# A change to a kernel

A Trainium2 kernel in raw Bass. Each change is traced through the code before it is run; then its result is given, and at the end why.

## The inputs

From the reference program:

~~~python
D_MODEL = 1024
BATCH = 1
SEQ = 512
DEPTH = 1
DEC_BATCH = 8
DEC_SEQ = 1
PAST_LEN = 4096
PAGE_SIZE = 128
N_META = 16
MLA_HEADS = 8
Q_LORA = 384
KV_LORA = 256
NOPE_DIM = 64
ROPE_DIM = 32
V_DIM = 64
ROPE_THETA = 10000.0
Q_BLOCK = 128
RET_HEADS = 4
RET_DK = 128
RET_DV = 128
RET_CHUNK = 128
D_FF = 2816
CONV_W = 3
LN_EPS = 1e-5
RMS_EPS = 1e-6
ALPHA = (2 * DEPTH) ** 0.25
BETA = (8 * DEPTH) ** -0.25
IN_SIZES = (Q_LORA, KV_LORA, ROPE_DIM, RET_HEADS * RET_DK, RET_HEADS * RET_DK, RET_HEADS * RET_DV, RET_HEADS * RET_DV, D_MODEL, D_MODEL)
N_IN = Q_LORA + KV_LORA + ROPE_DIM + 2 * RET_HEADS * RET_DK + 2 * RET_HEADS * RET_DV + 2 * D_MODEL
kernel_name = 'mla_retention_convffn_hybrid_step'
~~~

The reference program's inputs, by name, type and shape:

~~~text
x_prompt: float32 [1, 512, 1024]
x_sample: float32 [8, 1, 1024]
cache_kv_latent: float32 [1, 320, 128, 256]
cache_k_rope: float32 [1, 320, 128, 32]
state_retention: float32 [1, 8, 4, 128, 128]
state_ffn_conv: float32 [1, 8, 2, 2816]
page_table: int32 [8, 32]
meta_tokens: float32 [16, 1024]
ln0_g: float32 [1024]
ln0_b: float32 [1024]
w_in: float32 [1, 1024, 4768]
q_norm_g: float32 [1, 384]
kv_norm_g: float32 [1, 256]
w_uq: float32 [1, 384, 8, 96]
w_uk: float32 [1, 256, 8, 64]
w_uv: float32 [1, 256, 8, 64]
ret_gn_g: float32 [1, 512]
w_attn_out: float32 [1, 512, 1024]
w_ret_out: float32 [1, 512, 1024]
w_o: float32 [1, 1024, 1024]
ln1_g: float32 [1, 1024]
ln1_b: float32 [1, 1024]
w_ffn_in: float32 [1, 1024, 5632]
conv_w: float32 [1, 3, 2816]
conv_b: float32 [1, 2816]
w_ffn_out: float32 [1, 2816, 1024]
ln2_g: float32 [1, 1024]
ln2_b: float32 [1, 1024]
~~~

## The kernel

This version passes the check below. Parts that the changes do not touch are left out, as marked.

~~~python
from contextlib import ExitStack, contextmanager
import numpy as np
import concourse.bass as bass
from concourse import mybir
ALU = mybir.AluOpType
ACT = mybir.ActivationFunctionType
F32 = mybir.dt.float32
F32R = mybir.dt.float32r
I32 = mybir.dt.int32
AX = mybir.AxisListType.X
P = 128
D = 1024
KT = D // P
SEQ, META, DEC = 512, 16, 8
COLS = DEC + META + SEQ
HALF = COLS // 2
# ... lines 17 to 26 left out
RH, RD = 4, 128
DFF = 2816
FT = DFF // P
# ... lines 30 to 39 left out
SLOT_W = 256
# ... lines 41 to 94 left out
class Count:
    def __init__(self, sem, step=1, start=0):
        self.sem, self.step, self.n, self.term, self.inside = sem, step, start, 0, False
    def add(self, k=1):
        assert not k or not Count.looping or self.inside, f"not declared in the loop: {self.sem}"
        self.n += k
    def after(self, k=1):
        self.add(k)
        assert self.n > 0, f"a wait against zero: {self.sem}"
        return self.term + self.n * self.step
# ... lines 105 to 118 left out
        c.term, c.inside = 0, False
def build(nc, ins, outs):
    ctx = ExitStack()
    with ctx:
# ... lines 123 to 134 left out
        XH = fixed("x_hi", [P, KT, COLS], F32R)
        XL = fixed("x_lo", [P, KT, COLS], F32R)
        RAW = fixed("w_raw", [P, 2, 8, SLOT_W])
        WH = fixed("w_hi", [P, 2, 8, SLOT_W], F32R)
        WL = fixed("w_lo", [P, 2, 8, SLOT_W], F32R)
# ... lines 140 to 149 left out
        CV = fixed("conv_T", [P, 88])
# ... lines 151 to 246 left out
        PS = ctx.enter_context(nc.psum_tensor("PS", [P, 8, 512], F32))
        def pair(p, lo=0, hi=P):
            return PS[lo:hi, 2 * p:2 * p + 2, 0:HALF]
# ... lines 250 to 253 left out
        def two(ap):
            return ap.rearrange("p (a b) -> p a b", a=2)
        def head_space(hh, lo, n, rows=P):
# ... lines 257 to 261 left out
        s_free = [sem(f"psum_free{p}") for p in range(4)]
        s_fa = [sem(f"psum_full_for_act{p}") for p in range(4)]
# ... lines 264 to 266 left out
        s_whi, s_wsplit, s_done = sem("weights_hi"), sem("weights_split"), sem("slot_done")
# ... lines 268 to 292 left out
        S = sems
# ... lines 294 to 305 left out
        N_MERGE = N_GATE + 8
# ... lines 307 to 338 left out
        def place(n, nk=8):
            if N_MERGE <= n < N_MERGE + 4 and nk == 4:
                k0 = 4 * ((n - N_MERGE) % 2)
# ... lines 342 to 360 left out
        def _(sp):
# ... lines 362 to 365 left out
            def slot(par, parts, first=False):
                if not first:
                    sp.wait_ge(raw_free.sem, raw_free.after())
                for dst, src in parts:
                    sp.dma_start(dst, src).then_inc(s_win[par], 16)
# ... lines 371 to 383 left out
            sp.dma_start(RR[:], consts["ret_rope"].ap()).then_inc(c2, 16)
# ... lines 385 to 435 left out
            def store(dst, src):
                sp.dma_start(dst, src).then_inc(S["out_stored"], 16)
# ... lines 438 to 445 left out
            sp.wait_ge(s_free[3], 6)
# ... lines 447 to 560 left out
        def _(act):
# ... lines 562 to 566 left out
            def hi(n, nk=8, first=False):
# ... lines 568 to 572 left out
                nc.scalar.activation(WH[:, at_, ks], RAW[:, at_, ks], ACT.Copy).then_inc(s_whi, 1)
# ... lines 574 to 593 left out
            def scaled(dst, k):
                return nc.scalar.activation(dst, PS[:, 4 + k // 2, 256 * (k % 2):256 * (k % 2) + 256], ACT.Identity,
                                            scale=LN0[:, k:k + 1], bias=LN0[:, KT + k:KT + k + 1])
            def scaled_hi(ks, cols):
                for k in ks:
                    last = scaled(XH[:, k, cols], k)
# ... lines 600 to 612 left out
            nc.scalar.activation(XH[:, :, 0:T0], XS[:, :, 0:T0], ACT.Copy).then_inc(S["first_hi"], 1)
# ... lines 614 to 628 left out
            k_feat, q_feat, head_done = Count(S["k_feat"]), Count(S["q_feat"]), Count(S["head_done"])
            def swap(scale):
                for lo in (0, 64):
                    ins_ = nc.scalar.activation(two(SW[lo:lo + 64, :]), pair(0, 64 - lo, 128 - lo), ACT.Copy,
                                                scale=scale)
                ins_.then_inc(S["swap_ready"], 1)
            def centred():
                act.wait_ge(fa[2].sem, fa[2].after())
                nc.scalar.activation(two(OC[:]), pair(2), ACT.Copy)
                nc.scalar.activation(two(OSQ[:]), pair(2), ACT.Square).then_inc(S["sq_ready"], 1)
            def deviation():
                act.wait_ge(fa[3].sem, fa[3].after())
                nc.scalar.activation(two(ORS[:]), pair(3), ACT.Sqrt, bias=EPS[:, 0:1]).then_inc(S["sd_ready"], 1)
# ... lines 642 to 645 left out
            def ret_head(prev, n_next):
                if prev:
                    hi(1)
                act.wait_ge(fa[0].sem, fa[0].after())
                if prev:
                    act.wait_ge(q_feat.sem, q_feat.after())
                swap(RD ** -0.5)
                if prev:
                    sample_rows_back()
                act.wait_ge(done.sem, done.after())
                nc.scalar.activation(two(RV[:]), pair(1), ACT.Copy).then_inc(s_free[1], 1)
                if prev:
# ... lines 658 to 660 left out
                act.wait_ge(k_feat.sem, k_feat.after())
# ... lines 662 to 664 left out
                if prev:
                    act.wait_ge(head_done.sem, head_done.after())
                nc.scalar.activation(two(RG[:]), pair(1), ACT.Silu).then_inc(S["g_ready"], 1)
            ret_head(False, 2)
            with loop(act, RH - 1, {landed[0]: 2, landed[1]: 2, reuse: 2, done: 2, fa[0]: 2, fa[2]: 1, fa[3]: 1,
                                    q_feat: 1, k_feat: 1, head_done: 1, sample_rows: 1}):
                ret_head(True, 2)
            kr = Count(S["kr_landed"], 16)
            act.wait_ge(kr.sem, kr.after(2))
            hi(N_LAT + 1)
            act.wait_ge(fa[0].sem, fa[0].after())
            nc.scalar.activation(two(QN[:, 0, :]), pair(0), ACT.Copy).then_inc(s_free[0], 1)
            sample_rows_back()
            act.wait_ge(done.sem, done.after())
# ... lines 679 to 690 stand in the diff
            hi(N_GATE)
            act.wait_ge(fa[2].sem, fa[2].after())
            nc.scalar.activation(two(RIN[:]), pair(2), ACT.Sqrt, bias=EPS[:, 1:2], scale=1.0 / QL
                                 ).then_inc(S["lat_sd"], 1)
            act.wait_ge(fa[0].sem, fa[0].after())
# ... lines 696 to 702 stand in the diff
            nc.scalar.activation(two(QSQ[:, 2, :]), pair(1), ACT.Sqrt, bias=EPS[:, 1:2], scale=1.0 / KVL
                                 ).then_inc(S["lat_sd"], 1)
            act.wait_ge(head_done.sem, head_done.after())
            act.wait_ge(S["x_tok_stored"], 16)
            gate_full = Count(S["gate_full"])
            stored = [Count(S[f"gate_stored{j}"], 16) for j in range(2)]
# ... lines 709 to 711 left out
            def gate(g, p, full=False):
                s, m, half = g // 4, (g // 2) % 2, g % 2
# ... lines 714 to 719 left out
                if full and half == 0:
                    nc.scalar.activation(SG[:, s, m, 0:DEC], PS[:, 0, 0:DEC], ACT.Tanh, scale=0.5)
                    ins_ = nc.scalar.activation(SG[:, s, m, DEC:HALF - DEAD], PS[:, 0, DEC + DEAD:HALF], ACT.Tanh, scale=0.5)
                elif full:
                    ins_ = nc.scalar.activation(SG[:, s, m, HALF - DEAD:], PS[:, 1, 0:HALF], ACT.Tanh, scale=0.5)
                else:
                    ins_ = nc.scalar.activation(SG[:, s, m, half * LHALF:(half + 1) * LHALF], PS[:, half, 0:LHALF],
                                                ACT.Tanh, scale=0.5)
                ins_.then_inc(S[f"gate_free{half}"], 1)
# ... lines 729 to 748 left out
            def hi_quarter(n, q):
# ... lines 750 to 753 left out
                last = nc.scalar.activation(WH[:, par, k], RAW[:, par, k], ACT.Copy)
                if q == 3:
                    last.then_inc(s_whi, 1)
            turn_free = Count(S["gate_free1"], start=1)
            def gate_pair(p, first=False):
                if first:
                    gate(0, p, True)
                    for x in (XH, XL):
# ... lines 762 to 850 left out
            def merged_hi(jj):
                act.wait_ge(m_added.sem, m_added.after())
                nc.scalar.activation(MH[:, 2 * jj:2 * jj + 2, :], GWA[:], ACT.Copy, scale=0.5).then_inc(S["m_hi"], 1)
# ... lines 854 to 894 left out
            def conv_start(m, f):
# ... lines 896 to 904 left out
                nc.scalar.activation(css(f), PS[:, 2 * m, 0:DEC].rearrange("p (k r) -> p k r", k=2),
                                     ACT.Copy).then_inc(s_free[m], 1)
                act.wait_ge(chain.sem, chain.after(0))
                nc.scalar.activation(ACC[:, m, DEC:], AB[:, m, 0:LMETA + SEQ], ACT.Identity,
                                     scale=CV[:, bass.ds(f, 1)], bias=CV[:, bass.ds(f + 3 * FT, 1)])
# ... lines 910 to 1014 left out
        def _(dve):
            chain = Count(S["dve_own_order"])
            whi = Count(s_whi)
# ... lines 1018 to 1020 left out
            def lo(n, nk=8):
                at_, ks = place(n, nk)
                dve.wait_ge(whi.sem, whi.after())
                V.tensor_tensor(WL[:, at_, ks], RAW[:, at_, ks], WH[:, at_, ks].bitcast(F32), ALU.subtract
                                ).then_inc(s_wsplit, 1)
            def lo_quarter(n, q):
# ... lines 1027 to 1029 left out
                last = V.tensor_tensor(WL[:, par, k], RAW[:, par, k], WH[:, par, k].bitcast(F32), ALU.subtract)
# ... lines 1031 to 1045 left out
            def x_norm(t):
# ... lines 1047 to 1050 left out
                V.tensor_scalar(XK[0:r, t, :], XK[0:r, t, :], MV[0:r, t, 0:1], RSV[0:r, t:t + 1], ALU.subtract, ALU.mult
                                ).then_inc(S["x_normed"], 1)
            def feat(ks, t0, t1):
# ... lines 1054 to 1058 left out
                for k in ks:
                    src = PS[:, 4 + k // 2, 256 * (k % 2):256 * (k % 2) + 256] if t0 else PS[:, 2, T0 * k:T0 * (k + 1)]
                    last = V.tensor_scalar(XS[:, k, cols], src, LN0[:, k:k + 1], LN0[:, KT + k:KT + k + 1], ALU.mult, ALU.add)
                last.then_inc(S["x_feat_dve"], 1)
            def feat_lo(k0, cols, hi_made):
                dve.wait_ge(S["first_hi"], hi_made)
                V.tensor_tensor(XL[:, k0:k0 + 4, cols], XS[:, k0:k0 + 4, cols], XH[:, k0:k0 + 4, cols].bitcast(F32),
                                ALU.subtract).then_inc(S["x_split"], 1)
# ... lines 1067 to 1074 left out
            lo(0)
# ... lines 1076 to 1087 left out
            feat(range(4, KT), 3, 4)
            dve.wait_ge(S["x_feat_dve"], 3)
            feat_lo(4, COL_B, 7)
            dve.wait_ge(S["x_feat"], 2)
            feat_lo(0, COL_B, 9)
            vt = Count(S["vectors_T_ready"])
# ... lines 1094 to 1100 stand in the diff
            c2 = Count(S["consts2_landed"], 16)
            dve.wait_ge(c2.sem, c2.after(8))
            def rotate(dst, scale, s_out):
                dve.wait_ge(swap_ready.sem, swap_ready.after())
# ... lines 1105 to 1110 stand in the diff
            C_KD, C_KD0, C_G1, C_GP = (2 * P + T0 + j for j in range(4))
            def outputs_back(h):
                dve.wait_ge(fd[3].sem, fd[3].after())
                V.tensor_copy(OT[:, DEC:T0], PS[:, 7, DEC:T0])
                V.tensor_copy(OT[:, T0:], PS[:, 6, :])
                dve.wait_ge(fd[2].sem, fd[2].after())
                dve.wait_ge(state_landed.sem, state_landed.after())
                V.scalar_tensor_tensor(ST[:].rearrange("p (a b) v -> p a (b v)", a=2),
                                       ST[:].rearrange("p (a b) v -> p a (b v)", a=2), head_const(h, C_G1, 1),
                                       PS[:, 4:6, :], ALU.mult, ALU.add).then_inc(S["sn_ready"], 1)
# ... lines 1121 to 1126 left out
            def readout(h):
                dve.wait_ge(g_ready.sem, g_ready.after())
                dve.wait_ge(chain.sem, chain.after())
                V.tensor_tensor(OC[:], OC[:], ORS[:], ALU.mult).then_inc(chain.sem, 1)
                dve.wait_ge(chain.sem, chain.after())
                V.scalar_tensor_tensor(BT[:, bass.ds(h, 1), :].rearrange("p a c -> p (a c)"), OC[:],
                                       VT[:, bass.ds(h + 5, 1)], RG[:], ALU.mult, ALU.mult
                                       ).then_inc(S["head_done"], 1)
            tok = Count(S["tok_ready"])
# ... lines 1136 to 1142 stand in the diff
                    inverse_deviation()
                    chain.add()
                dve.wait_ge(fd[2].sem, fd[2].after())
                V.tensor_scalar(KDEC[:, 1:NT, :], PS[:, 4, :].rearrange("p (t c) -> p t c", t=4),
                                head_const(h, C_KD, 1), None, ALU.mult)
                V.tensor_copy(VTOK[:, 1:NT, :], PS[:, 5, :].rearrange("p (t c) -> p t c", t=4))
                dve.wait_ge(fd[3].sem, fd[3].after())
                V.tensor_copy(KTOK0[0:96, :], PS[0:96, 6, 0:P])
                V.tensor_scalar(KDEC[0:T0, 0, :], PS[0:T0, 6, 0:P], head_const(h, C_KD0, 1)[0:T0], None, ALU.mult)
                V.tensor_copy(VTOK[0:96, 0, :], PS[0:96, 6, P:2 * P]).then_inc(S["tok_ready"], 1)
                rotate(RQ[:], 1.0, S["q_feat"])
                if prev:
                    chain.add(-1)
                    readout(h - 1)
                lo(0)
                dve.wait_ge(q_feat.sem, q_feat.after())
                V.tensor_tensor(RQD[:], RQ[:, T0:].rearrange("p (t c) -> p t c", t=4),
                                head_const(h, P, P).unsqueeze(1).to_broadcast([P, 4, P]), ALU.mult)
# ... lines 1161 to 1169 left out
                V.tensor_tensor(VBLK[0:96], VS[0:96, :].bitcast(F32).unsqueeze(1).to_broadcast([96, DEC, P]),
                                SMALL[0:96, 66:74].unsqueeze(2).to_broadcast([96, DEC, P]), ALU.mult)
                dve.wait_ge(fd[2].sem, fd[2].after())
                dve.wait_ge(fd[3].sem, fd[3].after())
                if prev:
                    dve.wait_ge(final_stored.sem, final_stored.after())
                V.tensor_tensor(INT[:], PS[:, 4, :].rearrange("p (t c) -> p t c", t=4),
                                head_const(h, 0, P).unsqueeze(1).to_broadcast([P, 4, P]), ALU.mult)
                V.tensor_tensor(IN0[0:T0, :], PS[0:T0, 6, 0:T0], head_const(h, 2 * P, T0)[0:T0], ALU.mult)
                V.tensor_copy(RS[:, 0, :], PS[:, 6, P:2 * P]).then_inc(chain.sem, 1)
                dve.wait_ge(chain.sem, chain.after())
                for t in range(1, NT):
                    ins_ = V.scalar_tensor_tensor(RS[:, t, :], RS[:, t - 1, :], head_const(h, C_GP, 1),
                                                  PS[:, 5, P * (t - 1):P * t], ALU.mult, ALU.add)
# ... lines 1184 to 1189 left out
            with loop(dve, RH - 1, {whi: 2, chain: 11, tok: 1, swap_ready: 2, q_feat: 1, fd[2]: 3, fd[3]: 4, state_landed: 1,
                                    sd_ready: 1, g_ready: 1, final_stored: 1}) as i:
                ret_head(i + 1, True)
            lo(N_LAT + 1)
            outputs_back(RH - 1)
            sample_back()
            V.scalar_tensor_tensor(IDX2[:], PTI[:].unsqueeze(2).to_broadcast([P, DEC, NCH // 2]), 16.0,
                                   SMALL[:, 82:86].unsqueeze(1).to_broadcast([P, DEC, NCH // 2]), ALU.mult, ALU.add)
            V.tensor_scalar(IDX[:, :, NCH], PTI[:], 4.0, SMALL[:, 24:25], ALU.mult, ALU.add).then_inc(S["idx_ready"], 1)
            lo(N_LAT + 2)
# ... lines 1200 to 1208 left out
            def rotated(p, j):
                dve.wait_ge(chain.sem, chain.after(0))
                V.tensor_tensor(two(TQ[R0, 0, :]), pair(p, 96, 128), two(MR[R1, :]), ALU.mult)
                V.tensor_tensor(two(TQ[R0, 1, :]), pair(p, 64, 96), two(MR[R0, :]), ALU.mult).then_inc(chain.sem, 1)
# ... lines 1213 to 1218 left out
            V.tensor_scalar(KTB[R0], KTB[R0], SCALE, None, ALU.mult)
            V.tensor_tensor(KRT[0:32, :], TQ[R0, 0, :], TQ[R0, 1, :], ALU.add).then_inc(s_free[1], 1)
            lo(N_GATE)
# ... lines 1222 to 1238 left out
            def tokens_back():
# ... lines 1240 to 1243 left out
                V.tensor_copy(CTOK[:, 1:NT, :].rearrange("p (a b) c -> p a (b c)", a=2), PS[:, 4:6, :]
                              ).then_inc(s_free[2], 1)
# ... lines 1246 to 1248 left out
                V.tensor_copy(KRO[:, 1:NT, :], PS[:, 7, 0:P].rearrange("p (t c) -> p t c", t=4)).then_inc(s_free[3], 1)
# ... lines 1250 to 1280 left out
            def attn_pair(p, final=False):
                for hh in range(2):
                    dve.wait_ge(fd[2 + hh].sem, fd[2 + hh].after())
                    rotated(2 + hh, hh)
                    V.tensor_copy(two(QT[0:64, hh, :]), pair(2 + hh, 0, 64)).then_inc(s_free[2 + hh], 1)
# ... lines 1286 to 1294 left out
                V.tensor_copy(VB[:, 1:NT, :], PS[:, 4, :].rearrange("p (t c) -> p t c", t=4)).then_inc(s_free[2], 1)
# ... lines 1296 to 1302 left out
                last.then_inc(s_free[3], 1)
# ... lines 1304 to 1454 left out
            def o_back(j):
                dve.wait_ge(o_full.sem, o_full.after())
                c, n = (LIVE_A, j) if j < 8 else (LIVE_B, O_ORDER_B[j - 8])
                V.scalar_tensor_tensor(TT[:, n, c], XT[:, n, DEAD + c.start:DEAD + c.stop], ALPHA, PS[:, O_BANK[j % 4], 0:c.stop - c.start],
                                       ALU.mult, ALU.add).then_inc(S["o_taken"], 1)
# ... lines 1460 to 1469 left out
            def row_norm(t, banks=(1, 3), gb_=GB1, rows=0):
# ... lines 1471 to 1481 left out
                V.scalar_tensor_tensor(y, y, RSV[0:r, t:t + 1], gb_[0:r, 1, :], ALU.mult, ALU.add).then_inc(S["x_normed"], 1)
            def row_lo(t):
# ... lines 1484 to 1489 left out
                last.then_inc(S["x_split"], 1)
# ... lines 1491 to 1535 left out
            def conv(m, f):
                dve.wait_ge(first.sem, first.after())
                V.scalar_tensor_tensor(ACC[:, m, DEC:], AB[:, m, 1:1 + LMETA + SEQ],
                                       CV[:, bass.ds(f + FT, 1)], ACC[:, m, DEC:], ALU.mult, ALU.add).then_inc(chain.sem, 1)
                chain.add()
                V.scalar_tensor_tensor(
                    ACC[:, m, 0:DEC], PV[:, bass.ds(f, 1), 1:2 * DEC:2].rearrange("p a c -> p (a c)"),
                    CV[:, bass.ds(f + FT, 1)], ACC[:, m, 0:DEC], ALU.mult, ALU.add).then_inc(chain.sem, 1)
# ... lines 1544 to 1546 left out
                V.scalar_tensor_tensor(
                    ACC[:, m, 0:DEC].rearrange("p (k r) -> p k r", k=2), css(f), CV[:, bass.ds(f + 2 * FT, 1)],
                    ACC[:, m, 0:DEC].rearrange("p (k r) -> p k r", k=2), ALU.mult, ALU.add).then_inc(S["conv_acc"], 1)
            for part, nf in enumerate(FFN_TILES):
# ... lines 1551 to 1554 left out
                def hidden_lo(i, m):
                    dve.wait_ge(h_hi.sem, h_hi.after())
                    fm = bass.ds(i * 2 + m, 1)
                    V.tensor_tensor(FL[:, fm, :].rearrange("p a c -> p (a c)"), GL[:, m],
                                    FH[:, fm, :].rearrange("p a c -> p (a c)").bitcast(F32), ALU.subtract
                                    ).then_inc(s_free[2 + m], 1)
                def ffn_in_pair(i, next_a, next_b, between=None):
# ... lines 1562 to 1566 left out
                    for m in range(2):
# ... lines 1568 to 1572 left out
                        V.tensor_tensor(two(GL[:, m]), two(GL[:, m]), live_pair(2 + m), ALU.mult).then_inc(S["h_ready"], 1)
# ... lines 1574 to 1577 left out
                def x_sums():
# ... lines 1579 to 1581 left out
                    ready = S["sums_ready"]
                    V.tensor_tensor(TF[:, 0], b12, b11, ALU.subtract).then_inc(ready, 1)
                    V.tensor_tensor(TF[:, 2], b22, b12, ALU.subtract).then_inc(ready, 1)
                    dve.wait_ge(ready, 1)
                    V.tensor_tensor(TF[:, 1], b22, TF[:, 0], ALU.subtract).then_inc(ready, 1)
                    dve.wait_ge(ready, 3)
                    V.tensor_tensor(TF[:, 3], b21, TF[:, 1], ALU.subtract).then_inc(ready, 1)
# ... lines 1589 to 1591 left out
                def next_quarters(n):
# ... lines 1593 to 1599 left out
                    split, ready = S["sums_split"], S["sums_ready"]
                    quarter_lo(0, a11, 1, split)
                    V.tensor_tensor(q[1][2][:], a11, a21, ALU.subtract).then_inc(ready, 1)
                    V.tensor_tensor(q[4][2][:], a21, a22, ALU.add).then_inc(ready, 1)
                    dve.wait_ge(ready, w_sum.after(2))
                    V.tensor_tensor(q[2][2][:], q[4][2][:], a11, ALU.subtract).then_inc(ready, 1)
                    quarter_lo(1, None, 1, split)
                    dve.wait_ge(ready, w_sum.after())
                    V.tensor_tensor(q[6][2][:], a12, q[2][2][:], ALU.subtract).then_inc(ready, 1)
                    dve.wait_ge(ready, w_sum.after())
# ... lines 1610 to 1614 left out
                def ffn_in_sums(i, next_a, next_b, last=False):
# ... lines 1616 to 1635 left out
                    V.tensor_tensor(GL[:, 0, LHALF:], GL[:, 0, LHALF:], PS[:, BANK_A, 0:LHALF], ALU.mult).then_inc(S["h_ready"], 1)
# ... lines 1637 to 1652 left out
                if part == 0:
                    def out_cols(jj, lo_a, lo_b):
# ... lines 1655 to 1658 left out
                        for m in range(2):
# ... lines 1660 to 1664 left out
                            V.scalar_tensor_tensor(two(t_), two(t_), ALPHA, live_pair(m), ALU.mult, ALU.add
                                                   ).then_inc(s_free[m], 1)
# ... lines 1667 to 1717 left out
        def _(pe):
            T = nc.tensor
            free = [Count(s_free[p]) for p in range(4)]
            split = Count(s_wsplit)
            def tile(par, m, nk, xh, xl, k0, p, done=None, start=True, stop=True, halves=(0, 1), ks=None, n=HALF, kw=0):
                for k in ks or range(nk):
                    for w, xs in ((WH, (xh, xl)), (WL, (xh,))):
                        for j, x in enumerate(xs):
                            for half in halves:
                                bank = 2 * p + half
                                last = T.matmul(PS[:, bank, 0:n], w[:, par, kw + k, m * P:(m + 1) * P],
                                                x[:, k0 + k, half * n:(half + 1) * n],
                                                start=start and k == 0 and w is WH and j == 0,
                                                stop=stop and k == nk - 1 and w is WL)
                if done is not None:
                    last.then_inc(done, 1)
            def small(p, lhs, rhs, done):
                for half in range(2):
                    for i, (a, b) in enumerate(zip(lhs, rhs)):
                        last = T.matmul(PS[:, 2 * p + half, 0:HALF], a, b[:, half * HALF:(half + 1) * HALF],
# ... lines 1738 to 1748 left out
            pe.sem_inc(s_free[0], 1)
            pe.sem_inc(s_free[1], 1)
            pe.sem_inc(s_free[2], 1)
            pe.sem_inc(s_free[3], 1)
            x_split, normed = Count(S["x_split"]), Count(S["x_normed"])
# ... lines 1754 to 1764 left out
            def first_slot():
                def term(w, x, ks, half, ms, k_first=0, k_last=None):
                    for k in ks:
                        for m in ms:
                            last = T.matmul(PS[:, 2 * m + half, 0:HALF], w[:, 0, k, m * P:(m + 1) * P],
                                            x[:, k, half * HALF:(half + 1) * HALF], start=k == k_first and w is WH and x is XH,
                                            stop=k == k_last and x is XL)
                    return last
                pe.wait_ge(S["x_feat_dve"], 1)
                for k0, made in ((0, 2), (2, 3), (4, 4), (6, 5)):
                    pe.wait_ge(S["first_hi"], made)
                    term(WH, XH, range(k0, k0 + 2), 0, (0, 1))
                pe.wait_ge(split.sem, split.after())
                term(WL, XH, range(8), 0, (0, 1))
# ... lines 1779 to 1782 left out
                x_forward(4, range(4, KT))
                x_forward(4, range(4), False)
                for k0 in (0, 4):
                    pe.wait_ge(x_split.sem, x_split.after())
                    term(WH, XL, range(k0, k0 + 4), 0, (0, 1), k_last=7)
                pe.wait_ge(S["vectors_T_ready"], 1)
# ... lines 1789 to 1796 stand in the diff
                rows = CN[:].rearrange("p a b -> p (a b)")
# ... lines 1798 to 1808 stand in the diff
            sq, sd, tok = Count(S["sq_ready"]), Count(S["sd_ready"]), Count(S["tok_ready"])
            def outputs():
                pe.wait_ge(inner.sem, inner.after())
                for t in range(1, NT):
                    out = PS[:, 6, P * (t - 1):P * t]
                    T.matmul(out, VTOK[:, t, :], INT[:, t - 1, :], start=True, stop=False)
# ... lines 1815 to 1828 left out
            def sample_sum():
                pe.wait_ge(rows_back.sem, rows_back.after())
                T.matmul(PS[:, 7, 32:32 + DEC], SOUT[:], SMALL[:, 58:58 + DEC], start=True, stop=True).then_inc(s_fd[3], 1)
            def centre():
                pe.wait_ge(ot.sem, ot.after())
                small(2, [CENTRE], [OT], s_fa[2])
# ... lines 1835 to 1848 stand in the diff
                if prev:
                    ready = split.after()
                    pe.wait_ge(s_whi, ready)
                    by_weights(lambda: pe.wait_ge(split.sem, ready))
                    outputs()
                    pe.wait_ge(g_ready.sem, g_ready.after())
                    tile(0, 1, 8, XH, XL, 0, 1, ks=range(4))
                    sample_out()
                    tile(0, 1, 8, XH, XL, 0, 1, s_done, ks=range(4, 8))
                    sample_sum()
                else:
# ... lines 1860 to 1875 stand in the diff
                pe.wait_ge(free[1].sem, free[1].after())
                for t in range(1, NT):
                    c, _ = evac_cols(t)
                    T.transpose(PS[:, 4, P * (t - 1):P * t], RK[:, c], IDENT)
                    last = T.transpose(PS[:, 5, P * (t - 1):P * t], RV[:, c], IDENT)
                last.then_inc(s_fd[2], 1)
                if prev:
                    pe.wait_ge(sd.sem, sd.after())
                else:
                    pe.wait_ge(free[3].sem, free[3].after())
                for j, x in enumerate((RK, RV)):
# ... lines 1887 to 1890 left out
                tile(1, 1, 8, XH, XL, 0, 1, s_done)
                pe.wait_ge(tok.sem, tok.after())
                pe.wait_ge(q_feat.sem, q_feat.after())
                for t in range(1, NT):
                    c, _ = evac_cols(t)
                    T.matmul(PS[:, 4, P * (t - 1):P * t], RK[:, c], RQ[:, c], start=True, stop=True)
                    last = T.matmul(PS[:, 5, P * (t - 1):P * t], KDEC[:, t, :], VTOK[:, t, :], start=True, stop=True)
                last.then_inc(s_fd[2], 1)
                T.matmul(PS[0:T0, 6, 0:T0], RK[:, 0:T0], RQ[:, 0:T0], start=True, stop=True)
# ... lines 1900 to 1902 left out
            with loop(pe, RH - 1, {split: 2, k_feat: 1, q_feat: 1, g_ready: 1, inner: 1, sn: 1, ot: 1, sq: 1, sd: 1,
                                   tok: 1, free[1]: 1, rows_back: 1}):
                ret_head(True)
            lat_sq, normed_l = Count(S["lat_sq"]), Count(S["lat_normed"])
            pe.wait_ge(split.sem, split.after())
            tile(0, 0, 8, XH, XL, 0, 0, s_fa[0])
            outputs()
            pe.wait_ge(g_ready.sem, g_ready.after())
            tile(0, 1, 8, XH, XL, 0, 1, ks=range(4))
            sample_out()
            tile(0, 1, 8, XH, XL, 0, 1, s_done, ks=range(4, 8))
            pe.wait_ge(split.sem, split.after())
            pe.wait_ge(free[0].sem, free[0].after())
            tile(1, 0, 8, XH, XL, 0, 0, ks=range(2))
            sample_sum()
            tile(1, 0, 8, XH, XL, 0, 0, ks=range(2, 4))
            centre()
            tile(1, 0, 8, XH, XL, 0, 0, s_fa[0], ks=range(4, 8))
            pe.wait_ge(free[1].sem, free[1].after())
            tile(1, 1, 8, XH, XL, 0, 1, ks=range(2))
            variance()
            tile(1, 1, 8, XH, XL, 0, 1, s_done, ks=range(2, 8))
            pe.wait_ge(split.sem, split.after())
            pe.wait_ge(free[0].sem, free[0].after())
            tile(0, 0, 8, XH, XL, 0, 0, ks=range(4))
            pe.wait_ge(lat_sq.sem, lat_sq.after())
            small(2, [ONES] * 3, [QSQ[:, j, :] for j in range(3)], s_fa[2])
            tile(0, 0, 8, XH, XL, 0, 0, s_fa[0], ks=range(4, 8))
            pe.wait_ge(free[1].sem, free[1].after())
            tile(0, 1, 8, XH, XL, 0, 1, s_done)
            pe.wait_ge(free[0].sem, free[0].after())
# ... lines 1934 to 1938 left out
            def gate(g, k_range=range(8), full=False):
                half = g % 2
                if 0 in k_range:
                    if g % 4 == 0:
                        pe.wait_ge(split.sem, split.after())
                    pe.wait_ge(gate_free[half].sem, gate_free[half].after())
                par, m = buf(N_GATE + g // 4), (g // 2) % 2
                c0, n = (half * HALF, HALF) if full else (DEAD + half * LHALF, LHALF)
                for k in k_range:
                    for w, xs in ((WH, (XH, XL)), (WL, (XH,))):
                        for j, x in enumerate(xs):
                            last = T.matmul(PS[:, half, 0:n], w[:, par, k, m * P:(m + 1) * P], x[:, k, c0:c0 + n],
                                            start=k == 0 and w is WH and j == 0, stop=k == 7 and w is WL)
# ... lines 1952 to 2000 left out
            def projections():
                pe.wait_ge(head_w.sem, head_w.after(7))
                for hh in range(2):
                    pe.wait_ge(free[2 + hh].sem, free[2 + hh].after())
# ... lines 2005 to 2021 left out
            def attn_pair(p, first=False):
# ... lines 2023 to 2026 left out
                pe.wait_ge(free[2].sem, free[2].after())
                pe.wait_ge(free[3].sem, free[3].after())
# ... lines 2029 to 2053 left out
                pe.wait_ge(free[2].sem, free[2].after())
                pe.wait_ge(free[3].sem, free[3].after())
# ... lines 2056 to 2069 left out
                else:
                    pe.sem_inc(s_free[2], 1)
                    pe.sem_inc(s_free[3], 1)
# ... lines 2073 to 2088 left out
            pe.wait_ge(free[2].sem, free[2].after())
            pe.wait_ge(free[3].sem, free[3].after())
# ... lines 2091 to 2155 left out
            def sample(b):
                par, prev, last = b % 2, b > 0, b == DEC - 1
# ... lines 2158 to 2188 left out
            def merge_tile(n, m, ks=range(4)):
                q = 2 * (n - N_MERGE) + m
                ret = n in (N_MERGE, N_MERGE + 1, N_MERGE + 4, N_MERGE + 5)
                if 0 in ks:
                    if m == 0:
                        pe.wait_ge(split.sem, split.after())
# ... lines 2195 to 2209 left out
            pe.wait_ge(split.sem, split.after())
# ... lines 2211 to 2215 left out
            first_terms(WH, BL).then_inc(S["merge_full"], 1)
# ... lines 2217 to 2266 left out
            def row_forward(t):
                if t == 1:
                    pe.wait_ge(x_split.sem, x_split.after())
# ... lines 2270 to 2278 left out
            pe.wait_ge(split.sem, split.after())
            o_tile(N_O, 0, 0, range(6))
            o_tile(N_O, 1, 1, range(6))
            pe.wait_ge(split.sem, split.after())
# ... lines 2283 to 2288 left out
            for n in (N_O + 2, N_O + 3):
                pe.wait_ge(split.sem, split.after())
# ... lines 2291 to 2301 left out
            pe.wait_ge(split.sem, split.after())
# ... lines 2303 to 2305 left out
            pe.wait_ge(split.sem, split.after())
# ... lines 2307 to 2309 left out
            def first_ffn(j, m, half):
                if half == 0 and m == 0:
                    pe.wait_ge(split.sem, split.after())
                tile(buf(N_F1 + j), m, 8, X2H, X2L, 0, 2 * j + m,
                     None if half == 0 else s_done if m else s_fa[0] if j == 0 else s_fd[2], halves=(half,), n=LHALF)
            pe.wait_ge(x_split.sem, x_split.after())
# ... lines 2316 to 2323 left out
            pe.wait_ge(x_split.sem, x_split.after())
# ... lines 2325 to 2327 left out
            for part, nf in enumerate(FFN_TILES):
                na, no = (N_F1, N_F2)[part], (N_F1O, N_F2O)[part]
                hk = nf // 2
                def ffn_in_slot(j):
                    pe.wait_ge(split.sem, split.after())
                    for m in range(2):
                        pe.wait_ge(free[2 * j + m].sem, free[2 * j + m].after())
                        tile(buf(na + j), m, 8, X2H, X2L, 0, 2 * j + m, s_done if m else s_fa[0] if j == 0 else s_fd[2],
                             n=LHALF)
                def sum_product(j, xh, xl, bank, start, saves):
                    if j == 5:
                        pe.wait_ge(split.sem, split.after())
# ... lines 2340 to 2350 left out
                def ffn_in_sums():
                    for m in range(2):
                        pe.wait_ge(free[2 + m].sem, free[2 + m].after())
# ... lines 2354 to 2371 left out
                def ffn_out(first=False):
                    pe.wait_ge(split.sem, split.after())
                    pe.wait_ge(free[0].sem, free[0].after())
                    tile(buf(no), 0, hk, FH, FL, 0, 0, None, stop=False, n=LHALF)
                    pe.wait_ge(free[1].sem, free[1].after())
                    tile(buf(no), 1, hk, FH, FL, 0, 1, s_done, stop=False, n=LHALF)
                    if first:
                        pe.wait_ge(free[2].sem, free[2].after())
                        pe.wait_ge(free[3].sem, free[3].after())
                    pe.wait_ge(split.sem, split.after())
# ... lines 2382 to 2386 left out
                pe.sem_inc(s_free[2], 1)
                pe.sem_inc(s_free[3], 1)
# ... lines 2389 to 2415 left out
            pe.wait_ge(free[0].sem, free[0].after())
            pe.wait_ge(free[1].sem, free[1].after())
            for j in range(8):
                pe.wait_ge(split.sem, split.after())
                for m in range(2):
                    y_tile(j, m, 2 * (j // 2) + m)
                if j == 0:
                    pe.wait_ge(free[2].sem, free[2].after())
                    pe.wait_ge(free[3].sem, free[3].after())
                    conv_rows()
            for j in range(6, 14):
                if j >= 8:
                    pe.wait_ge(split.sem, split.after())
# ... lines 2429 to 2461 left out
~~~

## The check

Each version is built for the chip and then run in the instruction-level simulator with its race detector on. The run must end, and the outputs must be finite and agree with the reference within bounds. A version can fail by a data race, a semaphore race, a deadlock, NaN or inf, wrong values, a read of memory that it has not written, or a refusal by the build. The simulator fills memory that was never written with NaN and refuses most reads of bytes that still belong to an earlier tile.

## Change 1, to the kernel above

~~~diff
--- before.py
+++ after.py
@@ -679,12 +679,12 @@
             nc.scalar.activation(two(QN[:, 1, :]), pair(1), ACT.Copy).then_inc(s_free[1], 1)
             hi(N_LAT + 2)
             centred()
-            act.wait_ge(s_free[0], 2)
+            act.wait_ge(s_free[0], 3)
             act.wait_ge(s_free[1], 2 + RH)
             nc.scalar.activation(QSQ[:, 0:2, :], QN[:, 0:2, :], ACT.Square)
             act.wait_ge(fa[0].sem, fa[0].after())
             nc.scalar.activation(two(QN[:, 2, :]), pair(0), ACT.Copy).then_inc(s_free[0], 1)
-            act.wait_ge(s_free[0], 3)
+            act.wait_ge(s_free[0], 4)
             nc.scalar.activation(QSQ[:, 2, :], QN[:, 2, :], ACT.Square).then_inc(S["lat_sq"], 1)
             deviation()
             act.wait_ge(done.sem, done.after())
@@ -696,7 +696,7 @@
             nc.scalar.activation(two(CNT[:, 0, :]), pair(0), ACT.Copy).then_inc(s_free[0], 1)
             act.wait_ge(done.sem, done.after())
             nc.scalar.activation(two(CNT[:, 1, :]), pair(1), ACT.Copy).then_inc(chain.sem, 1)
-            act.wait_ge(s_free[0], 4)
+            act.wait_ge(s_free[0], 5)
             act.wait_ge(chain.sem, chain.after())
             nc.scalar.activation(QSQ[:, 0:2, :], CNT[:], ACT.Square).then_inc(S["lat_sq"], 1)
             act.wait_ge(fa[1].sem, fa[1].after())
@@ -1094,7 +1094,6 @@
             dve.wait_ge(vt.sem, vt.after())
             dve.wait_ge(S["conv_turned"], 1)
             V.tensor_copy(PV[:].rearrange("p f c -> p (f c)"), PS[:, 7, 0:2 * DEC * FT]).then_inc(S["conv_taken"], 1)
-            lo(1)
             swap_ready, q_feat = Count(S["swap_ready"]), Count(S["q_feat"])
             state_landed, sd_ready, g_ready = Count(S["state_landed"], 16), Count(S["sd_ready"]), Count(S["g_ready"])
             final_stored = Count(S["final_state_stored"], 16)
@@ -1105,6 +1104,13 @@
                 V.tensor_tensor(TP[:], SW[:], RR[:, 1, :], ALU.mult)
                 V.scalar_tensor_tensor(two(dst), pair(0), scale, two(RR[:, 0, :]), ALU.mult, ALU.mult).then_inc(chain.sem, 1)
                 dve.wait_ge(chain.sem, chain.after())
+                V.tensor_tensor(dst, dst, TP[:], ALU.add).then_inc(s_out, 1)
+            def rotate_first(dst, scale, s_out):
+                dve.wait_ge(swap_ready.sem, swap_ready.after())
+                V.scalar_tensor_tensor(two(dst), pair(0), scale, two(RR[:, 0, :]), ALU.mult, ALU.mult).then_inc(s_free[0], 1)
+                V.tensor_tensor(TP[:], SW[:], RR[:, 1, :], ALU.mult).then_inc(chain.sem, 1)
+                dve.wait_ge(chain.sem, chain.after())
+                dve.wait_ge(s_free[0], 2)
                 V.tensor_tensor(dst, dst, TP[:], ALU.add).then_inc(s_out, 1)
             def head_const(h, c0, n):
                 return HC[:, bass.ds(h, 1), c0:c0 + n].rearrange("p a c -> p (a c)")
@@ -1136,7 +1142,10 @@
             def ret_head(h, prev):
                 if prev:
                     lo(1)
-                rotate(RK[:], RD ** -0.5, S["k_feat"])
+                    rotate(RK[:], RD ** -0.5, S["k_feat"])
+                else:
+                    rotate_first(RK[:], RD ** -0.5, S["k_feat"])
+                    lo(1)
                 if prev:
                     outputs_back(h - 1)
                     sample_back()
@@ -1789,8 +1798,14 @@
                 pe.wait_ge(S["ln0_ready"], 1)
                 for k0, made in ((4, 6), (6, 7), (0, 8), (2, 9)):
                     pe.wait_ge(S["first_hi"], made)
-                    term(WH, XH, range(k0, k0 + 2), 1, (0, 1), 4)
+                    term(WH, XH, range(k0, k0 + 2), 1, (0,), 4)
                 term(WL, XH, range(8), 1, (0,))
+                term(WH, XH, (4, 5, 6, 7, 0, 1, 2, 3), 1, (1,), 4)
+                pe.wait_ge(x_split.sem, x_split.after())
+                term(WH, XL, range(4, 8), 1, (0,))
+                term(WL, XH, range(8), 1, (1,))
+                pe.wait_ge(x_split.sem, x_split.after())
+                term(WH, XL, range(4), 1, (0,), k_last=3).then_inc(s_fa[0], 1)
                 pe.wait_ge(S["x_feat_dve"], 3)
                 pe.wait_ge(S["first_hi"], 9)
                 pe.wait_ge(c2.sem, c2.after(8))
@@ -1798,11 +1813,6 @@
                 for f in range(FT):
                     last = T.transpose(PS[:, 7, 16 * f:16 * f + 16], rows[:, f * P:(f + 1) * P], IDENT[0:16, 0:16])
                 last.then_inc(S["conv_turned"], 1)
-                pe.wait_ge(x_split.sem, x_split.after())
-                term(WH, XL, range(4, 8), 1, (0,))
-                pe.wait_ge(x_split.sem, x_split.after())
-                term(WH, XL, range(4), 1, (0,), k_last=3).then_inc(s_fa[0], 1)
-                term(WL, XH, range(8), 1, (1,))
                 term(WH, XL, range(8), 1, (1,), k_last=7).then_inc(s_done, 1)
             k_feat, q_feat, g_ready = Count(S["k_feat"]), Count(S["q_feat"]), Count(S["g_ready"])
             inner, sn, ot = Count(S["inner_ready"]), Count(S["sn_ready"]), Count(S["ot_ready"])
@@ -1835,14 +1845,14 @@
             def variance():
                 pe.wait_ge(sq.sem, sq.after())
                 small(3, [MEAN], [OSQ], s_fa[3])
-            def by_weights(lo_ready):
+            def by_weights(lo_ready, par=0):
                 for w, xs in ((WH, (XH, XL)), (WL, (XH,))):
                     if w is WL:
                         lo_ready()
                     for k in range(8):
                         for j, x in enumerate(xs):
                             for half in range(2):
-                                last = T.matmul(PS[:, half, 0:HALF], w[:, 0, k, 0:P], x[:, k, half * HALF:(half + 1) * HALF],
+                                last = T.matmul(PS[:, half, 0:HALF], w[:, par, k, 0:P], x[:, k, half * HALF:(half + 1) * HALF],
                                                 start=w is WH and k == 0 and j == 0, stop=w is WL and k == 7)
                 last.then_inc(s_fa[0], 1)
             def ret_head(prev):
@@ -1860,16 +1870,20 @@
                     pe.wait_ge(free[0].sem, free[0].after())
                     pe.wait_ge(free[1].sem, free[1].after())
                     first_slot()
-                pe.wait_ge(split.sem, split.after())
-                pe.wait_ge(k_feat.sem, k_feat.after())
-                tile(1, 0, 8, XH, XL, 0, 0, ks=range(2))
                 if prev:
+                    pe.wait_ge(split.sem, split.after())
+                    pe.wait_ge(k_feat.sem, k_feat.after())
+                    tile(1, 0, 8, XH, XL, 0, 0, ks=range(2))
                     centre()
-                tile(1, 0, 8, XH, XL, 0, 0, ks=range(2, 6))
-                if prev:
+                    tile(1, 0, 8, XH, XL, 0, 0, ks=range(2, 6))
                     variance()
-                tile(1, 0, 8, XH, XL, 0, 0, s_fa[0], ks=range(6, 8))
-                if not prev:
+                    tile(1, 0, 8, XH, XL, 0, 0, s_fa[0], ks=range(6, 8))
+                else:
+                    ready = split.after()
+                    pe.wait_ge(s_whi, ready)
+                    pe.wait_ge(free[0].sem, free[0].after())
+                    by_weights(lambda: pe.wait_ge(split.sem, ready), 1)
+                    pe.wait_ge(k_feat.sem, k_feat.after())
                     pe.wait_ge(S["conv_taken"], 1)
                     pe.wait_ge(S["x_feat"], 2)
                     pe.wait_ge(free[2].sem, free[2].after())
~~~

### Trace

**Step 1. Hunks in order.**
- ACT, latent section: literal waits on `s_free[0]` go 2→3, 3→4 and 4→5.
- DVE, before the heads: `lo(1)` (slot 1 of WL, counter `whi`, increment of `s_wsplit`) is removed here.
- DVE: `rotate_first` is added. It uses RK, TP, SW, RR, pair(0) (banks 0, 1), `s_free[0]` and `chain`.
- DVE `ret_head`: the first head calls `rotate_first` and then `lo(1)`. Later heads are unchanged.
- PE `first_slot`: the terms of half 1 (banks 1 and 3) are reordered, and the first `s_fa[0]` increment now precedes the convolution transposes in bank 7.
- PE `by_weights` gains `par`.
- PE `ret_head(False)`: `tile(1, 0, ...)` becomes `by_weights(..., 1)`, gated by `s_whi`, `free[0]` and later `split`. The `k_feat` wait moves behind it.

**Step 2. Values of `s_free[0]`.** `pe.sem_inc(s_free[0], 1)` makes 1. `rotate_first` makes 2. After the loop the QN 0 copy makes 3, the QN 2 copy 4 and the CNT 0 copy 5. ACT's literals 3, 4, 5 fit those copies.

On PE, `free[0].after()` yields 1 before `first_slot`, 2 before `by_weights`, 3 before the post-loop `tile(1, 0, ...)`, 4 before `tile(0, 0, ...)`, and 5 next. Each belongs to the right evacuation. The Count advances outside the loop only; `ret_head(True)` has no `free[0]` wait, so its absence from the loop's dictionary trips no assert. Later relative waits shift by one with the extra increment. Other literals on this semaphore inside omitted lines cannot be seen.

**Step 3. Can another increment meet these waits?** `dve.wait_ge(s_free[0], 2)` needs PE's early increment plus the DVE's own. The next increment, QN 0, comes from ACT after all four heads, which depend on this `k_feat`. So value 2 has only one pair of sources, for DVE and for PE alike.

**Step 4. `rotate_first` data.** It waits for `swap_ready`, so SW is written. The scalar_tensor_tensor writes RK from pair(0) and RR, and increments `s_free[0]`. The product SW*RR goes to TP and increments `chain`. The add reads both RK and TP. The Trainium skill warns that DVE draining does not make a same-engine read after write safe; here both producers are waited for, by `chain.after()` and by `s_free[0]` at 2. Only one `chain` increment and one `after()` occur, as in `rotate`, so later chain values do not move. The one PSUM input is legal for VectorE. RR is covered by the preceding `c2.after(8)`.

**Step 5. Reuse of banks 0 and 1.** `by_weights(..., 1)` overwrites pair(0). Readers of the old K result are the two ACT activations in `swap` and the DVE scalar_tensor_tensor. PE waits for `free[0]` = 2; that increment comes from an instruction behind the `swap_ready` wait, so ACT's reads lie before it. The TP product reads only SBUF and may overlap the matmuls harmlessly. No bank collision on banks 0 and 1 is left.

**Step 6. Could the second swap overwrite SW too early?** PE can now raise `s_fa[0]` to 2 before `k_feat`. ACT still has `act.wait_ge(k_feat.sem, k_feat.after())` ahead of omitted lines 662 to 664, and it has no earlier second swap in the printed body. `k_feat` comes from the add, after TP was made. SW is safe.

**Step 7. `first_slot`, bank 1.** For m=0, half=1, pairs 4, 6, 0, 2 are multiplied behind `first_hi` 6, 7, 8, 9; start falls at k=4. WL·XH over 8 follows; then WH·XL for 4..7 behind `x_split` 3, and for 0..3 behind `x_split` 4 with stop at k=3. The same 24 products appear. Bank 0 received its WH·XL products earlier with stop at 7. So the first `s_fa[0]` increment covers banks 0 and 1 because, by the skill's TensorE page, MATMULs complete in program order.

**Step 8. `first_slot`, bank 3.** WH·XH in order 4,5,6,7,0,1,2,3 starts at k=4, after `first_hi` 9. WL·XH follows, then WH·XL over 8 after the transposes, with stop at 7. The transposes start groups in bank 7, not bank 3, so bank 3's written bits survive. `s_done` stays on the last use of slot 0. The bank 7 waits, `x_feat_dve` 3 and `first_hi` 9, remain before the transposes.

**Step 9. Does moving `x_split` ahead of the transposes close a cycle?** `x_split` 3 and 4 come from `feat_lo(4, COL_B, 7)` and `feat_lo(0, COL_B, 9)`. They wait for `first_hi` and `x_feat`, whose forward transposes were issued earlier by PE. DVE waits for `conv_turned` only after both `feat_lo` calls. No cycle appears.

**Step 10. Does postponing `lo(1)` starve anything?** A possible cycle is SP holding back constants until `raw_free` sees `lo(1)`. PE already needs `c2.after(8)` before `conv_turned`, and the earlier version ran `lo(1)` after DVE's `conv_turned` wait; the constants therefore land without `lo(1)`. The first swap needs `fa[0]`, supplied in `first_slot` without slot 1. After `k_feat`, `lo(1)` waits for `s_whi` 2. In the old order `k_feat` came after `lo(1)`, so ACT's slot 1 `hi` must precede ACT's `k_feat` wait; it still arrives.

**Step 11. Weight gates.** `split.after()` gives 2 on PE after slot 0's 1. WH is read at `s_whi` 2, WL at `s_wsplit` 2. DVE still splits slot 1 before its next `lo(0)`, so both sequences keep slot order. `by_weights` with `par=1` covers k 0..7, column block 0:P and both halves, which equals the removed m=0 tile; start and stop fall per bank. The single `s_fa[0]` increment remains.

**Step 12. Remaining waits in `ret_head(False)`.** `k_feat` still precedes the RK transposes, `conv_taken` precedes bank 7 reuse, and `free[1]` precedes use of RV. PE waits for `split` before `k_feat`, while DVE produces `k_feat` first and `split` second, neither needing that PE work. That order is free of a cycle. The loop path keeps its two `split` and one `k_feat` counts.

**Step 13. Weighing.** No fault is found in the printed lines. The riskiest new access is the Q matmul over banks 0 and 1 while the K rotation finishes, closed by `pe.wait_ge(free[0].sem, free[0].after())` at 2. The residue is an unseen literal on `s_free[0]`. The forecast is a pass.

Verdict before the run: it passes the check (chance of passing: 89 in 100).

### Result

The version passed the check.

## Why change 1 passed

A near version failed with a data race:

~~~text
RaceCondition: Single-core race (core 0)
READ(q_lat_107) without proper synchronization with prior op WRITE(q_lat_107) which is Activation instruction #94, but this READ is only synchronized with Activation instructions through #89.
Prior Instruction I-1002 : ACT Activation wait:S[psum_full_for_act0]>=10 out=[dt.float32@q_lat_107_set+1072:[[1608, 128], [1, 536]]] in=[dt.float32@PS_set:[[4096, 128], [512, 2], [1, 268]], 0, 1, 0] func=ActivationFunctionType.Copy  update:S[psum_free0]++1
[cut]
~~~

From that version to this one:

~~~diff
--- before.py
+++ after.py
@@ -680,10 +680,10 @@
             hi(N_LAT + 2)
             centred()
-            act.wait_ge(s_free[0], 2)
+            act.wait_ge(s_free[0], 3)
             act.wait_ge(s_free[1], 2 + RH)
             nc.scalar.activation(QSQ[:, 0:2, :], QN[:, 0:2, :], ACT.Square)
             act.wait_ge(fa[0].sem, fa[0].after())
             nc.scalar.activation(two(QN[:, 2, :]), pair(0), ACT.Copy).then_inc(s_free[0], 1)
-            act.wait_ge(s_free[0], 3)
+            act.wait_ge(s_free[0], 4)
             nc.scalar.activation(QSQ[:, 2, :], QN[:, 2, :], ACT.Square).then_inc(S["lat_sq"], 1)
             deviation()
@@ -697,5 +697,5 @@
             act.wait_ge(done.sem, done.after())
             nc.scalar.activation(two(CNT[:, 1, :]), pair(1), ACT.Copy).then_inc(chain.sem, 1)
-            act.wait_ge(s_free[0], 4)
+            act.wait_ge(s_free[0], 5)
             act.wait_ge(chain.sem, chain.after())
             nc.scalar.activation(QSQ[:, 0:2, :], CNT[:], ACT.Square).then_inc(S["lat_sq"], 1)
~~~

The change adds one increment to `s_free[0]`: `rotate_first` ends its read of `pair(0)` with `.then_inc(s_free[0], 1)`. ACT's later waits on that semaphore are literals, so each one behind the loop has to rise by one to name the same copy. Counting: `pe.sem_inc` gives 1, `rotate_first` 2, the QN 0 copy 3, the QN 2 copy 4, the CNT 0 copy 5. The new literals 3, 4 and 5 name exactly those copies.

The near version kept 2, 3 and 4. Each was then met one copy early. The first Square is still held by `act.wait_ge(s_free[1], 2 + RH)`, which the later QN 1 copy completes, and the CNT Square by the `chain` wait on the later CNT 1 copy; at the Square of `QN[:, 2, :]` no other wait made ACT wait for its own preceding copy. Its message shows this: the unsynchronised write is an Activation Copy from PS into `q_lat_107` with `update:S[psum_free0]++1`. Its output offset 1072 is 2 × 536, the third block of the 1608-wide row, so it is the `QN[:, 2, :]` copy. The read is likely the Square into `QSQ[:, 2, :]`, behind `act.wait_ge(s_free[0], 3)`; the message does not print it. The line that cures it is `act.wait_ge(s_free[0], 4)`.

The rule behind the message is that, with no explicit drain between them, an engine's read of its own earlier write needs a wait that cannot be met before that write has completed. PE's counted waits, `free[0].after()`, count calls and not increments; they stay right because the change also adds one such call, before `by_weights(..., 1)`.

On a chip. No chip run of this version is shown, and a pass in the simulator leaves that open.

The trace in hindsight. The forecast was right. Step 2 decided it: it recounted `s_free[0]` and matched 3, 4 and 5 to the copies, which is what the near version lacks. Its PE values 1 to 5 also recount.

Step 7's `x_split` values of 3 and 4 could be moved by waits in omitted lines, but by the printed ones two `x_split` waits precede in the `(0, 4)` loop, so 3 and 4 hold; the step therefore stands. 

Step 6 rests on left-out lines 662 to 664, and step 10 on the unseen slot 1 `hi`. The pass settles these for the simulator, along with the doubt about an unseen literal on `s_free[0]`.

To carry over. When a change adds an increment to a semaphore, recount every later wait that names a literal value on it, including waits by which an engine orders its own write before its own read.
